# A change to a kernel

A Trainium2 kernel in raw Bass. Each change is traced through the code before it is run; then its result is given, and at the end why.

## The inputs

From the reference program:

~~~python
D_MODEL = 1024
BATCH = 1
SEQ = 512
DEPTH = 2
DEC_BATCH = 8
DEC_SEQ = 1
PAST_LEN = 1024
PAGE_SIZE = 128
N_HEADS = 16
HEAD_DIM = 64
KV_HEADS_A = 4
KV_HEADS_B = 2
G_A = N_HEADS // KV_HEADS_A
G_B = N_HEADS // KV_HEADS_B
IDX_HEADS = 8
IDX_DIM = 64
TOPK_MAX = 256
WINDOW = 128
Q_BLOCK = 128
N_BUCKETS = 32
MAX_DISTANCE = 128
D_FF = 4 * D_MODEL
ALPHA = (2 * DEPTH) ** 0.25
BETA = (8 * DEPTH) ** -0.25
N_A_LAYERS = (DEPTH + 1) // 2
N_B_LAYERS = DEPTH // 2
LN_EPS = 1e-5
NEG = -1e30
ATTN_SCALE = HEAD_DIM ** -0.5
IDX_SCALE = IDX_HEADS ** -0.5 * IDX_DIM ** -0.5
A_SIZES = [N_HEADS * HEAD_DIM, KV_HEADS_A * HEAD_DIM, KV_HEADS_A * HEAD_DIM, IDX_HEADS * IDX_DIM, IDX_DIM, IDX_HEADS]
A_IN = sum(A_SIZES)
A_SPLIT_POINTS = [int(c) for c in np.cumsum(A_SIZES)[:-1]]
B_SIZES = [N_HEADS * HEAD_DIM, KV_HEADS_B * HEAD_DIM, KV_HEADS_B * HEAD_DIM]
B_IN = sum(B_SIZES)
B_SPLIT_POINTS = [int(c) for c in np.cumsum(B_SIZES)[:-1]]
~~~

The reference program's inputs, by name, type and shape:

~~~text
x_prompt: float32 [1, 512, 1024]
x_sample: float32 [8, 1, 1024]
cache_k: float32 [1, 80, 128, 4, 64]
cache_v: float32 [1, 80, 128, 4, 64]
cache_idx_k: float32 [1, 80, 128, 64]
state_win_k: float32 [1, 8, 128, 2, 64]
state_win_v: float32 [1, 8, 128, 2, 64]
page_table: int32 [8, 8]
rel_bias_table: float32 [32, 16]
a_w_in: float32 [1, 1024, 2120]
a_w_out: float32 [1, 1024, 1024]
a_idx_ln_g: float32 [1, 64]
a_idx_ln_b: float32 [1, 64]
b_w_in: float32 [1, 1024, 1280]
b_w_out: float32 [1, 1024, 1024]
b_sink: float32 [1, 16]
ln1_g: float32 [2, 1024]
ln1_b: float32 [2, 1024]
ln2_g: float32 [2, 1024]
ln2_b: float32 [2, 1024]
mlp_w1: float32 [2, 1024, 4096]
mlp_w2: float32 [2, 4096, 1024]
~~~

## The kernel

This version passes the check below. Parts that the changes do not touch are left out, as marked.

~~~python
from contextlib import ExitStack
import math
import numpy as np
import concourse.bass as bass
from concourse import mybir
F32 = mybir.dt.float32
F32R = mybir.dt.float32r
I32 = mybir.dt.int32
ALU = mybir.AluOpType
ACT = mybir.ActivationFunctionType
AXX = mybir.AxisListType.X
P = 128
D = 1024
KT = D // P
SEQ, DB = 512, 8
TOK = SEQ + DB
TG = TOK // 2
NH, HD = 16, 64
PAST, PAGE = 1024, 128
NPG = PAST // PAGE
POOL_PAGES = 80
IDXH = 8
TOPK_P, TOPK_S = 128, 256
NB_, MAXD = 32, 128
ALPHA = (2 * 2) ** 0.25
NEG = -1e30
TAKEN = -3.0e38
EPS = 1e-5
QSCALE = HD ** -0.5
ISCALE = IDXH ** -0.5 * HD ** -0.5
QT = SEQ // P
NATW = HD + IDXH + 256
PAIRS = NH // 2
A_IN, A_OUT, MLP0, B_IN, B_OUT, MLP1, U_END = 0, 14, 22, 86, 96, 104, 168
CHUNKS = 4
SKEW = 768
# ... lines 37 to 49 stand in the diff
    return KV_PLACE[n], 16 * (NPG * len(mine) - by_sp), 16 * by_sp
def kv_before(n):
    return max([m + 1 for m in range(n) if KV_PLACE[m] == KV_PLACE[n]], default=0)
# ... lines 53 to 58 left out
        self.steps = []
# ... lines 60 to 64 left out
        self.n0 = 0
# ... lines 66 to 68 left out
def bucket(dist):
    n = np.maximum(np.asarray(dist), 0)
    exact = NB_ // 2
    nf = np.maximum(n, exact).astype(np.float32)
    large = exact + (np.log(nf / np.float32(exact)) / np.float32(math.log(MAXD / exact))
                     * np.float32(NB_ - exact)).astype(np.int32)
# ... lines 75 to 81 stand in the diff
    i, j = np.arange(P)[:, None], np.arange(P)[None, :]
    c[:, C_ID:C_ID + P] = np.eye(P)
    c[:, C_ONE:C_ONE + P] = 1.0 / D
    c[:, C_CAUS:C_CAUS + P] = np.where(j <= i, 0.0, NEG)
    dist = i + P - np.arange(2 * P)[None, :]
# ... lines 87 to 96 stand in the diff
        base = nc.sbuf_base
        usable = nc.sbuf_usable_end
        def place(name, shape, dt=F32, at=None):
            n = int(np.prod(shape[1:]))
            if at is None:
                at = words[0]
                words[0] += (n + 7) // 8 * 8
            off = (base + 31) // 32 * 32 + 4 * at
            assert off + 4 * n <= usable, (name, off + 4 * n, usable)
            return nc.alloc_sbuf_tensor_at(name, shape, dt, offset=off)
        def sem(name):
            return ctx.enter_context(nc.semaphore(name))
        UQ = place("UQ", [P, 14, TOK])
        YA = place("YA", [P, KT, TOK], at=6 * TOK)
# ... lines 111 to 113 left out
        XH = place("XH", [P, KT, TOK], F32R)
        XL = place("XL", [P, KT, TOK], F32R)
        KVR = place("KVR", [P, 3, NPG, 256], at=xw)
        BT = place("BT", [P, NH, 512], at=xw + 16640)
        KVB = place("KVB", [P, 4, NPG, 256], at=xw + 16640)
        VNEW = place("VNEW", [1, DB, 256], at=xw + 3 * 2048)
        hw = words[0]
        HH = place("HH", [P, KT, TOK], F32R)
# ... lines 122 to 127 stand in the diff
        OV = place("OV", [NH, DB, 256], at=hw + 4104 + 1032)
        KVI = place("KVI", [P, 2, NPG, 256], at=hw)
        MK = place("MK", [P, QT, 512], F32R, at=0)
        PD = place("PD", [P, 1025], at=hw + 4096)
        PDW = place("PDW", [P, P], at=hw + 7344)
        KW = place("KW", [P, DB, 129], at=hw + 6304)
        words[0] = xw + 16640 + NH * 512
# ... lines 135 to 137 left out
        rw = words[0]
        RL = place("RL", [P, TOK])
        S32 = place("S32", [P, TOK])
        PTD = place("PTD", [P, NPG, P], at=rw)
        NAT = place("NAT", [P, 5, NATW])
# ... lines 143 to 149 stand in the diff
        RS = place("RS", [P, 2, 512], at=ww + 1536)
        VW = place("VW", [P, DB, P], at=ww)
# ... lines 152 to 159 left out
        CST = place("CST", [P, C_END])
# ... lines 161 to 164 left out
        TREP = place("TREP", [NB_, P])
        LNP = place("LNP", [P, 4, 2, KT])
# ... lines 167 to 173 stand in the diff
        KST = place("KST", [P, 5, 6])
        KMV = place("KMV", [P, 5, 2])
        KSD = place("KSD", [P, 5])
        MX8 = place("MX8", [P, 8])
        MX = place("MX", [P, 3, 8])
        NMX = place("NMX", [P, 3, 8])
        SM = place("SM", [P, 3, 8])
        SKE = place("SKE", [P, 3, 8])
        DST = place("DST", [P, 4])
# ... lines 183 to 191 left out
        caus = CST[:, C_CAUS:C_CAUS + P]
        ohd = CH[:, 0:1025]
        ohw = CH[:, 1025:1025 + P]
        PS = ctx.enter_context(nc.psum_tensor("PS", [P, 8, 512], F32))
        PSF = PS[:].rearrange("p a b -> p (a b)")
# ... lines 197 to 199 left out
        cst_in = sem("cst_in")
        pt_in = sem("pt_in")
        raw_in = [sem("raw_in0"), sem("raw_in1")]
# ... lines 203 to 211 left out
        unit_done = sem("unit_done")
        ev_act, ev_dve = sem("ev_act"), sem("ev_dve")
# ... lines 214 to 218 left out
        kit_mm, kit_ev = sem("kit_mm"), sem("kit_ev")
        seq_mm, seq_ev = sem("seq_mm"), sem("seq_ev")
        is_mm, is_relu, is_acc = sem("is_mm"), sem("is_relu"), sem("is_acc")
# ... lines 222 to 229 stand in the diff
        dt_mm, dt_ev, do_mm, do_hi, do_lo = (sem("dt_mm"), sem("dt_ev"), sem("do_mm"),
                                             sem("do_hi"), sem("do_lo"))
# ... lines 232 to 265 left out
        def wait_place(eng, n):
            if n == 4:
                eng.wait_ge(ds_sum, 1)
            if n == 6:
                eng.wait_ge(unit_done, A_OUT)
            if kv_before(n):
                eng.wait_ge(kv_used, kv_before(n))
        turns_a = Turns(lambda t: (0, t + 1))
        turns_b = Turns(lambda t: (max(t - 1, 0), t + 1))
        turns_b.n0 = turns_a.N
        def quad_banks(j):
            return PS[:, j:j + 5:4, 0:TG]
        block = ctx.enter_context(nc.Block())
        @block.sync
        def _(sp):
            def load_unit(u, slot):
                sp.dma_start(WRAW[:, slot, :, :].rearrange("p k m -> p (k m)"),
                             io["wall"][bass.ds(u, 1), :, :].rearrange("o p n -> (o p) n")
                             ).then_inc(raw_in[slot], 16)
# ... lines 285 to 287 left out
            sp.dma_start(PT[:], io["pt"]).then_inc(pt_in, 16)
            for q in range(4):
                k = slice(2 * q, 2 * q + 2)
                sp.dma_start(WN[:, k, :], io["wn"][:, k, :]).then_inc(x_in[q], 16)
                sp.dma_start(X32[:, k, :], io["xT"][:, k, :]).then_inc(x_in[q], 16)
# ... lines 293 to 299 stand in the diff
            sp.wait_ge(pt_in, 16)
            with sp.Fori(4 - IDX_SP, 4) as c:
# ... lines 302 to 316 left out
            sp.wait_ge(ds_sum, 1)
# ... lines 318 to 326 left out
            sp.wait_ge(kv_used, KV_PLACE.index(3, 4) + 1)
# ... lines 328 to 340 left out
        def _(pool):
# ... lines 342 to 348 left out
            def low_part(u, slot):
                pool.wait_ge(hi_done, u + 1)
                nc.gpsimd.tensor_tensor(WLO[:, slot], WRAW[:, slot], WHI[:, slot].bitcast(F32),
                                        ALU.subtract).then_inc(lo_pool, 1)
# ... lines 353 to 393 left out
        def _(pe):
            def unit(u, slot, hi, lo, waits=None):
                for k in range(KT):
                    if waits and k in waits:
                        waits[k]()
                    for w, parts in ((WHI, (hi, lo)), (WLO, (hi,))):
                        for x in parts:
                            for g in range(2):
                                mm = pe.matmul(PS[:, 2 * slot + g, 0:TG], w[:, slot, k, :],
                                               x[:, k, TG * g:TG * g + TG],
                                               start=(k == 0 and w is WHI and x is hi),
                                               stop=(k == KT - 1 and w is WLO))
                mm.then_inc(unit_done, 1)
# ... lines 407 to 513 left out
            def prompt_attention(tn, ktile, vtile, between=None, masked=False):
                n0 = tn.n0
                def logits(i):
# ... lines 517 to 529 left out
                    for e, g, at in tn.heads_at(i):
                        r = slice(HD * e, HD * e + HD)
                        at += 1024 * (i % 2)
                        mm = pe.matmul(PSF[:, at:at + w],
# ... lines 534 to 537 left out
                def turn(i):
# ... lines 539 to 542 left out
                    for e, g, at in tn.heads_at(i):
                        for o in range(at, at + (hi - lo) * P, P):
                            mm = pe.transpose(PSF[:, 2048 + o:2048 + o + P],
                                              PB[:, i % 3, o:o + P], ident)
                    mm.then_inc(pt_mm, 1)
                def output(i):
                    t, p, pairs, lo, hi = tn.steps[i]
                    pe.wait_ge(pt_ev, n0 + i + 1)
                    if i >= 2:
                        pe.wait_ge(o_lo, n0 + i - 1)
                    w = (hi - lo) * P
                    for kb in range(hi - lo):
                        for e in range(2):
                            probs = PTB[:, i % 2, 512 * e:512 * e + pairs * w].rearrange(
                                "p (g w) -> p g w", w=w)
                            mm = pe.matmul(PS[HD * e:HD * e + HD, 6 + i % 2, 0:pairs * P],
# ... lines 559 to 561 left out
                    mm.then_inc(o_mm, 1)
# ... lines 563 to 575 left out
            for k in range(KT):
                if k % 2 == 0:
                    pe.wait_ge(x_in[k // 2], 32)
                for t in range(5):
                    m = P if t < QT else DB
                    mm = pe.matmul(PS[0:m, t, 0:NATW], X32[:, k, t * P:t * P + m], WN[:, k, :],
# ... lines 582 to 588 stand in the diff
            pe.wait_ge(nat_ev, 5)
# ... lines 590 to 595 stand in the diff
                    for t in range(QT):
                        pe.transpose(PS[:, 4, t * P:(t + 1) * P],
                                     KID[:, t, :, :].rearrange("p a d -> p (a d)"), ident)
                    pe.transpose(PS[:, 5, 0:DB], KID[0:DB, 4, :, :].rearrange("p a d -> p (a d)"),
                                 CST[0:DB, 0:DB])
                    pe.wait_ge(wd_ready, 1)
# ... lines 602 to 640 stand in the diff
                    pe.wait_ge(ev_act, i * 2 + (s - 1))
                    unit(None, s, XH, XL)
            pe.wait_ge(ev_act, A_OUT)
            pe.wait_ge(qb_ready, 1)
            pe.wait_ge(is_relu, len(items))
            for c0, c1 in spans:
                pe.matmul(PSF[:, c0:c1], TREP[:], ohd[:, c0:c1], start=True, stop=False)
# ... lines 648 to 666 stand in the diff
                             PD[:, k * P:(k + 1) * P], ident)
            pe.transpose(PS[0:1, 6, 0:P], PD[:, 1024:1025], ident).then_inc(dt_mm, 1)
            pe.wait_ge(dt_ev, 1)
            pe.wait_ge(vnew_in, 16 * DB)
            for b in range(DB):
# ... lines 672 to 675 left out
                for k in range(NPG):
                    mm = pe.matmul(o, PTD[:, k, rows], kv_place(n)[:, k, :], start=(k == 0),
                                   stop=False)
                mm.then_inc(kv_used, 1)
                pe.matmul(o, PNEW[0:1, rows], VNEW[0:1, b, :], start=False, stop=True
                          ).then_inc(ov_mm, 1)
            for b in range(DB):
                pe.wait_ge(ov_ev, b // 2 + 1)
                for gp in range(2):
                    c = (2 * b + gp) * NH
                    mm = pe.transpose(PS[:, 0, c:c + NH], OV[:, b, gp * P:(gp + 1) * P],
                                      CST[0:NH, 0:NH])
            mm.then_inc(do_mm, 1)
# ... lines 689 to 694 left out
            pe.wait_ge(o_lo, turns_a.N)
# ... lines 696 to 742 left out
        def _(act):
            def high_part(u, slot, static=True):
                if isinstance(u, int):
                    act.wait_ge(raw_in[slot], 16 * (u // 2 + 1))
                    if u >= 2:
                        act.wait_ge(unit_done, u - 1)
                nc.scalar.activation(WHI[:, slot], WRAW[:, slot], ACT.Copy).then_inc(hi_done, 1)
# ... lines 750 to 889 left out
            def prompt_attention(tn, sink, between=None):
                n0 = tn.n0
                def exps(i):
                    t, p, pairs, lo, hi = tn.steps[i]
                    act.wait_ge(smx, n0 + i + 1)
                    for j, (e, g, at) in enumerate(tn.heads_at(i)):
                        x = PB[:, i % 3, at:at + (hi - lo) * P]
                        ins = nc.scalar.activation(x, x, ACT.Exp, bias=NMX[:, i % 3, j:j + 1],
                                                   accum_out=SM[:, i % 3, j:j + 1])
                    if sink:
                        x = SKE[:, i % 3, 0:2 * pairs]
                        ins = nc.scalar.activation(x, x, ACT.Exp)
                    ins.then_inc(pexp, 1)
                def turned(i):
                    t, p, pairs, lo, hi = tn.steps[i]
                    w = pairs * (hi - lo) * P
                    act.wait_ge(pt_mm, n0 + i + 1)
                    if i >= 2:
                        act.wait_ge(o_mm, n0 + i - 1)
                    nc.scalar.activation(
                        PTB[:, i % 2, :].rearrange("p (e w) -> p e w", e=2)[:, :, 0:w],
                        PS[:, 4:6, 0:w], ACT.Copy).then_inc(pt_ev, 1)
                def out_high(i):
                    t, p, pairs, lo, hi = tn.steps[i]
                    act.wait_ge(o_mm, n0 + i + 1)
                    nc.scalar.activation(
                        XH[:, p:p + pairs, t * P:(t + 1) * P],
                        PS[:, 6 + i % 2, 0:pairs * P].rearrange("p (g q) -> p g q", q=P),
                        ACT.Copy).then_inc(o_hi, 1)
                exps(0)
                exps(1)
                if between:
                    between(-1)
                for i in range(tn.N + 1):
                    if i < tn.N:
                        turned(i)
                    if i + 2 < tn.N:
                        exps(i + 2)
                    if between:
                        between(i)
                    if i >= 1:
                        out_high(i - 1)
# ... lines 932 to 946 left out
                                 ).then_inc(seq_ev, 1)
            act.wait_ge(kstat, 1)
# ... lines 949 to 964 stand in the diff
                    nc.scalar.activation(UQ[:, u, :].rearrange("p (g t) -> p g t", g=2),
                                         banks(u % 2), ACT.Copy).then_inc(ev_act, 1)
                else:
                    nc.scalar.activation(UQ[:, u, :].rearrange("p (g t) -> p g t", g=2),
                                         banks(u % 2), ACT.Copy, scale=QSCALE
                                         ).then_inc(ev_act, 1)
                if u == 2:
                    act.wait_ge(kit_mm, 1)
                    nc.scalar.activation(KIT[:, 0:512], PS[:, 4, :], ACT.Copy
# ... lines 974 to 985 stand in the diff
                    i0 = 32 * (u - STATIC_UNITS + 4)
                    act.dma_start(bass.AP(tensor=bskew.tensor, offset=i0 * (NH * SKEW + 1),
# ... lines 988 to 990 left out
                                  ).then_inc(toe_skew, 16)
            def query_evac(i, s):
# ... lines 993 to 1004 stand in the diff
                high_part(A_OUT + s, s)
            act.wait_ge(nat_ev, 5)
            act.dma_start(io["vp"], NAT[:, 0:QT, HD + IDXH:NATW]).then_inc(outs, 16)
            act.dma_start(io["vs"], NAT[0:DB, 4, HD + IDXH:NATW]).then_inc(outs, 16)
            act.wait_ge(kid, 1)
            act.dma_start(io["kip"], KID[:, 0:QT, 0, :]).then_inc(outs, 16)
            act.dma_start(io["kis"], KID[0:DB, 4, 0, :]).then_inc(outs, 16)
# ... lines 1012 to 1018 stand in the diff
                                 ACT.Copy)
            nc.scalar.activation(PNEW[:], PS[0:1, 6, 0:P], ACT.Copy).then_inc(dt_ev, 1)
            for q in range(4):
                act.wait_ge(ov_mm, 2 * q + 2)
                nc.scalar.activation(OV[:, 2 * q:2 * q + 2, :].rearrange("p b n -> p (b n)"),
                                     PS[0:NH, 4 + q, :], ACT.Copy).then_inc(ov_ev, 1)
            act.wait_ge(do_mm, 1)
            for gp in range(2):
                for e in range(2):
                    r = slice(HD * e, HD * e + HD)
                    src = PS[r, 0, 0:2 * P].rearrange("p (b g j) -> p g j b", b=DB, g=2)
# ... lines 1030 to 1036 left out
            for j in range(4):
                act.wait_ge(unit_done, B_IN + j + 1)
                nc.scalar.activation(UQ[:, 4 + j, :].rearrange("p (g t) -> p g t", g=2),
                                     quad_banks(j), ACT.Copy,
                                     scale=QSCALE if j >= 2 else 1.0).then_inc(ev_act, 1)
            def query_units(i0, i1):
                with act.Fori(i0, i1) as i:
                    for s in range(2):
                        act.wait_ge(unit_done, i * 2 + (B_IN + s + 1))
                        nc.scalar.activation(
                            UQ[:, bass.ds(i * 2 + (4 + s), 1), :].rearrange(
                                "p o (g t) -> p (o g) t", g=2),
                            banks(s), ACT.Copy, scale=QSCALE).then_inc(ev_act, 1)
                        act.wait_ge(raw_in[s], (i + (B_IN // 2 + 2)) * 16)
# ... lines 1051 to 1061 left out
            def sample_b(i):
                if i == -1:
                    act.wait_ge(d_mx, 2)
                    nc.scalar.activation(DST[:, 3:4], SND[:], ACT.Exp, bias=DST[:, 1:2])
                    nc.scalar.activation(PDW[:], PS[:, 6, 0:P], ACT.Exp, bias=DST[:, 1:2],
                                         accum_out=DST[:, 2:3]).then_inc(d_exp, 1)
# ... lines 1068 to 1088 left out
        def _(dve):
            V = nc.vector
            count = [0]
            def after(ins):
                count[0] += 1
                ins.then_inc(own, 1)
                dve.wait_ge(own, count[0])
            def low_part(u, slot):
                if isinstance(u, int):
                    dve.wait_ge(hi_done, u + 1)
                V.tensor_tensor(WLO[:, slot], WRAW[:, slot], WHI[:, slot].bitcast(F32),
                                ALU.subtract).then_inc(lo_dve, 1)
# ... lines 1101 to 1155 left out
            def last_units(n, b, ev, residual, nxt):
# ... lines 1157 to 1163 left out
                def shift(k0, k1):
                    y = YA[:, k0:k1, :]
                    mp = MP[:].rearrange("p (o t) -> p o t", o=1).broadcast_to([P, k1 - k0, TOK])
                    if residual:
                        ins = V.scalar_tensor_tensor(out=y, in0=X32[:, k0:k1, :],
                                                     scalar=float(ALPHA), in1=mp,
                                                     op0=ALU.mult, op1=ALU.subtract)
                    else:
                        ins = V.tensor_tensor(y, y, mp, ALU.subtract)
                    ins.then_inc(pre_done, 1)
                def tile(k, pre):
                    dve.wait_ge(unit_done, b + k + 1)
                    dve.wait_ge(pre_done, 4 * n + pre)
                    ya = halves(YA[:, k, :])
                    V.tensor_tensor(ya, ya, banks(k % 2), ALU.add).then_inc(ev_dve, 1)
# ... lines 1179 to 1337 left out
            def prompt_attention(tn, sink, between=None):
                n0 = tn.n0
                def softmax_in(i):
# ... lines 1341 to 1347 left out
                    for j, (e, g, at) in enumerate(tn.heads_at(i)):
# ... lines 1349 to 1352 left out
                        ins = V.tensor_tensor_reduce(out=PB[:, i % 3, at:at + w],
# ... lines 1354 to 1356 left out
                                                     accum_out=MX[:, i % 3, j:j + 1])
# ... lines 1358 to 1378 left out
                def out_low(i):
                    t, p, pairs, lo, hi = tn.steps[i]
                    dve.wait_ge(o_hi, n0 + i + 1)
# ... lines 1382 to 1403 left out
                dve.wait_ge(x_in[q], 32)
            V.tensor_tensor(XL[:], X32[:], XH[:].bitcast(F32), ALU.subtract).then_inc(x_lo, 1)
# ... lines 1406 to 1412 stand in the diff
                            CST[0:DB, C_WD:C_WD + HD].rearrange("p (b h) -> p b h", b=DB),
                            ALU.mult).then_inc(wd_ready, 1)
# ... lines 1415 to 1433 left out
            def sample_queries():
                dve.wait_ge(kit_ev, 2)
                dve.wait_ge(idx_in, 16 * NPG * (8 - IDX_SP))
                dve.wait_ge(idx_sp, 16 * NPG * IDX_SP)
                for half in range(2):
                    r = slice(HD * half, HD * half + HD)
                    ins = V.tensor_copy(
                        IK[r, :, 1024:1025],
                        KIT[r, SEQ:TOK].rearrange("p (c s) -> p c s", s=2)[:, :, half:half + 1])
                ins.then_inc(ikn_ready, 1)
                dve.wait_ge(z_qb, 1)
                dve.wait_ge(ev_act, 4)
                qv = QB[:, 0:320].rearrange("p (c x) -> p c x", x=80)
                for half in range(2):
                    for par in range(2):
                        src = UQ[HD * par:HD * par + HD, 0:4, SEQ:TOK].rearrange(
                            "p f (c s) -> p c s f", s=2)
                        ins = V.tensor_copy(qv[HD * half:HD * half + HD, :, 8 * half + par:
                                               8 * half + par + 8:2][:, :, 0:4], src[:, :, half, :])
                ins.then_inc(qib_ready, 1)
# ... lines 1454 to 1475 stand in the diff
                if h == 0:
                    ins = V.tensor_scalar(SC[:, t - 1, 0:w], RS[:, n % 2, 0:w], wi, None, ALU.mult)
                else:
                    ins = V.scalar_tensor_tensor(out=SC[:, t - 1, 0:w], in0=RS[:, n % 2, 0:w],
# ... lines 1480 to 1483 left out
            for t in range(1, QT):
                V.tensor_scalar(SC[:, t - 1, 0:t * P], SC[:, t - 1, 0:t * P], float(ISCALE), None,
                                ALU.mult)
# ... lines 1487 to 1493 stand in the diff
            for gp in range(2):
                for e in range(2):
                    r = slice(HD * e, HD * e + HD)
                    o = gp * 136 + 4 * e
# ... lines 1498 to 1508 stand in the diff
            def sample_normalise(n, probs, sink):
                dve.wait_ge(d_exp, n)
                if sink:
                    after(V.tensor_tensor(DST[:, 2:3], DST[:, 2:3], DST[:, 3:4], ALU.add))
                after(V.reciprocal(DST[:, 2:3], DST[:, 2:3]))
# ... lines 1514 to 1525 stand in the diff
                    r = slice(HD * e, HD * e + HD)
                    src = PS[r, 0, 0:2 * P].rearrange("p (b g j) -> p g j b", b=DB, g=2)
                    m, h = slice(4 * gp, 4 * gp + 4), 8 * gp + 4 * e
# ... lines 1529 to 1542 stand in the diff
                with dve.Fori(i0, i1) as i:
                    for s in range(2):
# ... lines 1545 to 1547 left out
            dve.wait_ge(ev_act, A_OUT + 1)
# ... lines 1549 to 1552 left out
            dve.wait_ge(ev_act, A_OUT + 10)
# ... lines 1554 to 1560 left out
            dve.wait_ge(bwin, NH)
            def sample_b(i):
# ... lines 1563 to 1566 left out
                if i == 2:
                    dve.wait_ge(do_hi, 2)
                    for e in range(2):
                        r = slice(HD * e, HD * e + HD)
                        src = PS[r, 7, 0:P].rearrange("p (b j) -> p j b", b=DB)
                        ins = V.tensor_tensor(XL[r, :, SEQ:TOK], src[:, 8 * e:8 * e + 8, :],
# ... lines 1573 to 1582 left out
def kernel(**inputs):
# ... lines 1584 to 1603 left out
    parts += [w_unit_list(wb, tiles(1024, 2) + q_b),
              w_unit_list(a["b_w_out"][0][np.concatenate(q_b)], tiles(0, 8))]
# ... lines 1606 to 1611 stand in the diff
    arrays = {
        "xT": x.T.reshape(KT, P, TOK).transpose(1, 0, 2),
# ... lines 1614 to 1621 left out
        "trep": np.tile(a["rel_bias_table"], (1, DB)),
# ... lines 1623 to 1625 left out
        "snd": np.tile(a["b_sink"][0], DB).reshape(P, 1),
        "swk": a["state_win_k"][0].reshape(DB, P, P).transpose(2, 0, 1),
# ... lines 1628 to 1633 stand in the diff
                  "wksT": (P, DB, P), "wvs": (P, DB, P)}
    nc = bacc.Bacc("TRN2", target_bir_lowering=False, num_devices=1)
    io, feeds = {}, {}
    for n, v in arrays.items():
        feeds[n] = np.ascontiguousarray(v)
        io[n] = nc.dram_tensor(n, v.shape, mybir.dt.from_np(v.dtype), kind="ExternalInput").ap()
    for n, s in out_shapes.items():
        io[n] = nc.dram_tensor(n, s, F32, kind="ExternalOutput").ap()
# ... lines 1642 to 1653 left out
~~~

## The check

Each version is built for the chip and then run in the instruction-level simulator with its race detector on. The run must end, and the outputs must be finite and agree with the reference within bounds. A version can fail by a data race, a semaphore race, a deadlock, NaN or inf, wrong values, a read of memory that it has not written, or a refusal by the build. The simulator fills memory that was never written with NaN and refuses most reads of bytes that still belong to an earlier tile. The race detector takes semaphore waits and drains, with what follows from them, as order. Queue order serves between TensorE's matmuls and transposes, except in the row-tile case below; on another engine it does not order a compute instruction's write after an earlier compute instruction's read, whatever the distance. It also counts as data races, when nothing orders them, two engines on one PSUM bank and 32-partition quadrant, reads included; two matmuls from different row tiles of one tiling mode into one bank and quadrant; and two Pool instructions in which different Q7 cores both read or both write the same 16 partitions, the cores being counted from each operand's start partition. A wait on an engine's compute instruction covers its earlier compute instructions. Most reads of SBUF or PSUM bytes last written under another tensor's name are refused, padding included.

## Change 1, to the kernel above

~~~diff
--- before.py
+++ after.py
@@ -37,13 +37,13 @@
 POOL_LO = (8, 16)
 LO_SKIP = POOL_LO[1] - POOL_LO[0]
 KV_PLACE = (0, 1, 2, 3, 7, 8, 4, 5, 6, 7, 8, 4, 5, 3, 6, 7)
-EARLY_ROUNDS = 17
-TOP_STEPS = 9
-EARLY_TOP = 6
+DIGITS, STEPS = 8, 3
+STEP = (128.0 / 2048, 8.0 / 2048, 1.0 / 2048)
+SLOT_OF = (0, 1, 2, 3, 4, 5, 6, 7, 9, 10, 11)
 SP_FROM = (0, 0, 8, 8, 8, 6) + 10 * (5,)
 IDX_SP = 2
 LAST_SLOTS, FIRST_SLOTS = (2, 3, 0, 1), (4, 5, 2, 3)
-STATIC_UNITS = 10
+STATIC_UNITS = 12
 def kv_wait(n):
     mine = [m for m in range(n + 1) if KV_PLACE[m] == KV_PLACE[n]]
     by_sp = sum(NPG - SP_FROM[m] for m in mine)
@@ -75,7 +75,7 @@
     return np.where(n < exact, n, np.minimum(large, NB_ - 1))
 def one_hot(dist):
     return (np.arange(NB_)[:, None] == bucket(dist)[None, :]).astype(np.float32)
-C_ID, C_ONE, C_CAUS, C_WIN, C_WD, C_REP, C_END = 0, 128, 256, 384, 640, 704, 832
+C_ID, C_ONE, C_CAUS, C_WIN, C_WD, C_BLK, C_END = 0, 128, 256, 384, 640, 704, 832
 H_SEQ, H_DEC, H_WIN, H_END = 0, 640, 640 + 1025, 640 + 1025 + 128
 def constants():
     c = np.zeros((P, C_END), np.float32)
@@ -87,10 +87,22 @@
     c[:, C_WIN:C_WIN + 2 * P] = np.where((dist >= 0) & (dist < P), 0.0, NEG)
     for b in range(DB):
         c[b, C_WD + 8 * b:C_WD + 8 * b + 8] = 1.0
-        c[b, C_REP + NH * b:C_REP + NH * b + NH] = 1.0
+        c[NH * b + 1:NH * b + NH, C_BLK + NH * b:C_BLK + NH * b + NH] = 1.0
     h = np.concatenate([one_hot(511 - np.arange(640)), one_hot(PAST - np.arange(PAST + 1)),
                         one_hot(P - 1 - np.arange(P))], axis=1)
     return c, np.ascontiguousarray(h)
+def digit_steps():
+    h = np.tile(np.arange(NH, dtype=np.uint64), DB)
+    first = h << 28
+    first = np.where(h >= 8, first ^ 0x80000000, first ^ 0xFFFFFFFF)
+    first[h == 0] = 0
+    cols = [first] + [h << (28 - 4 * r) for r in range(1, DIGITS)]
+    steps = np.zeros((P, 16), np.uint32)
+    steps[:, 0:DIGITS] = np.stack(cols, 1).astype(np.uint32)
+    steps[:, DIGITS:DIGITS + STEPS] = np.stack(
+        [(h.astype(np.float32) * np.float32(w)) for w in STEP], 1).view(np.uint32)
+    order = np.tile((PAST + 1 - np.arange(PAST + 1, dtype=np.float32)) / 2048, (P, 1))
+    return steps.view(np.float32), order.astype(np.float32)
 def program(nc, io):
     with ExitStack() as ctx:
         words = [0]
@@ -122,6 +134,7 @@
         HL = place("HL", [P, KT, TOK], F32R)
         IK = place("IK", [P, 4, 1025], at=hw)
         SR = place("SR", [HD, 1025], at=hw + 4104)
+        ORD = place("ORD", [P, 1025], at=hw + 4104)
         QB = place("QB", [P, 2176], at=hw + 4104 + 1032)
         PB = place("PB", [P, 3, 1024], at=hw)
         PTB = place("PTB", [P, 2, 1024], at=hw + 3072)
@@ -143,7 +156,8 @@
         kw = words[0]
         KID = place("KID", [P, 5, 2, HD])
         KIT = place("KIT", [P, TOK])
-        DS = place("DS", [DB, 1025])
+        DS = place("DS", [P, 1025])
+        MSK = place("MSK", [P, 1025], at=rw)
         ww = words[0]
         WN = place("WN", [P, KT, NATW])
         SC = place("SC", [P, 3, 512], at=ww)
@@ -167,7 +181,13 @@
         IGB = place("IGB", [P, 2, HD])
         SNK = place("SNK", [P, NH])
         SND = place("SND", [P, 1])
-        WB = place("WB", [HD, DB])
+        WB = place("WB", [HD, P])
+        HSB = place("HSB", [P, 16], I32, at=words[0])
+        HSF = place("HSF", [P, 16])
+        TB = place("TB", [P, 4], I32, at=words[0])
+        TF = place("TF", [P, 4])
+        CNT = place("CNT", [P, 1])
+        IND = place("IND", [P, 1])
         WD = place("WD", [DB, HD])
         PT = place("PT", [1, 64], I32)
         EPSC = place("EPSC", [P, 1])
@@ -222,8 +242,9 @@
         qib_ready, ikn_ready = sem("qib_ready"), sem("ikn_ready")
         ds_mm, ds_relu, ds_sum = sem("ds_mm"), sem("ds_relu"), sem("ds_sum")
         ds_ev = sem("ds_ev")
+        r_ind, r_dig, ord_in = sem("r_ind"), sem("r_dig"), sem("ord_in")
         wd_ready, wb_mm, wb_ev = sem("wd_ready"), sem("wb_mm"), sem("wb_ev")
-        top_p, top_s = sem("top_p"), sem("top_s")
+        top_p = sem("top_p")
         qb_ready = sem("qb_ready")
         kv_used = sem("kv_used")
         dl_mm, d_mx, d_exp, d_p = sem("dl_mm"), sem("d_mx"), sem("d_exp"), sem("d_p")
@@ -293,7 +314,7 @@
             for dst, src in ((CST[:], io["cst"]), (CH[:], io["csth"][:, 640:]),
                              (CHS[:], io["csth"][:, 0:640]), (TAB[:], io["table"]),
                              (TREP[:], io["trep"]), (LNP[:], io["lnp"]), (IGB[:], io["igb"]),
-                             (SNK[:], io["snk"]), (SND[:], io["snd"])):
+                             (SNK[:], io["snk"]), (SND[:], io["snd"]), (HSF[:], io["hst"])):
                 sp.dma_start(dst, src).then_inc(cst_in, 16)
             load_unit(0, 0)
             load_unit(1, 1)
@@ -582,7 +603,7 @@
                                    start=(k == 0), stop=(k == KT - 1))
                     if k == KT - 1:
                         mm.then_inc(nat_mm, 1)
-            pe.wait_ge(cst_in, 16 * 9)
+            pe.wait_ge(cst_in, 16 * 10)
             pe.matmul(PS[0:16, 6, 0:512], TAB[:], CHS[:, 0:512], start=True, stop=True)
             pe.matmul(PS[0:16, 7, 0:P], TAB[:], CHS[:, 512:640], start=True, stop=True
                       ).then_inc(seq_mm, 1)
@@ -590,6 +611,33 @@
             pe.wait_ge(x_lo, 1)
             items = [(t, h) for t in range(1, QT) for h in range(IDXH)]
             spans = ((0, 512), (512, 1024), (1024, 1025))
+            def index_scores():
+                pe.wait_ge(kit_ev, 2)
+                pe.wait_ge(wb_ev, 1)
+                pe.wait_ge(ev_act, 4)
+                for n, (t, h) in enumerate(items):
+                    if n >= 4:
+                        pe.wait_ge(is_relu, n - 3)
+                    r = slice(HD * (h % 2), HD * (h % 2) + HD)
+                    pe.matmul(PS[:, 4 + n % 4, 0:(t + 1) * P],
+                              UQ[r, h // 2, t * P:(t + 1) * P], KIT[r, 0:(t + 1) * P],
+                              start=True, stop=True).then_inc(is_mm, 1)
+            def sample_scores():
+                pe.wait_ge(is_relu, len(items))
+                pe.wait_ge(qib_ready, 1)
+                pe.wait_ge(ikn_ready, 1)
+                for c0, c1 in spans:
+                    for c in range(4):
+                        mm = pe.matmul(PSF[0:HD, 2048 + c0:2048 + c1],
+                                       QB[:, HD * c:HD * c + HD], IK[:, c, c0:c1],
+                                       start=(c == 0), stop=(c == 3))
+                    mm.then_inc(ds_mm, 1)
+            def digit(slot):
+                if slot in SLOT_OF:
+                    r = SLOT_OF.index(slot)
+                    pe.wait_ge(r_ind, r + 1)
+                    pe.matmul(PS[:, 7, r:r + 1], CST[:, C_BLK:C_BLK + P], IND[:],
+                              start=True, stop=True).then_inc(r_dig, 1)
             for u in range(STATIC_UNITS):
                 if u == 2:
                     pe.wait_ge(kid, 1)
@@ -602,39 +650,19 @@
                     pe.wait_ge(seq_ev, 1)
                     pe.transpose(PS[0:HD, 6, 0:DB], WD[:], CST[0:DB, 0:DB]).then_inc(kit_mm, 1)
                 if u == 5:
-                    pe.wait_ge(kit_ev, 2)
-                    pe.wait_ge(wb_ev, 1)
-                    pe.wait_ge(qib_ready, 1)
-                    pe.wait_ge(ikn_ready, 1)
-                    for c0, c1 in spans:
-                        for c in range(4):
-                            mm = pe.matmul(PSF[0:HD, 2048 + c0:2048 + c1],
-                                           QB[:, HD * c:HD * c + HD], IK[:, c, c0:c1],
-                                           start=(c == 0), stop=(c == 3))
-                        mm.then_inc(ds_mm, 1)
+                    index_scores()
+                    sample_scores()
                 if u == 6:
                     for n, (c0, c1) in enumerate(spans):
                         pe.wait_ge(ds_relu, n + 1)
-                        mm = pe.matmul(PSF[0:DB, 2048 + c0:2048 + c1], WB[:], SR[:, c0:c1],
+                        mm = pe.matmul(PSF[:, 2048 + c0:2048 + c1], WB[:], SR[:, c0:c1],
                                        start=True, stop=True)
                     mm.then_inc(ds_sum, 1)
-                if u >= STATIC_UNITS - 3:
-                    n0 = IDXH * (u - STATIC_UNITS + 3)
-                    for n in range(n0, n0 + IDXH):
-                        t, h = items[n]
-                        if n == 0:
-                            pe.wait_ge(ds_ev, 1)
-                            pe.wait_ge(ev_act, 4)
-                        if n >= 4:
-                            pe.wait_ge(is_relu, n - 3)
-                        r = slice(HD * (h % 2), HD * (h % 2) + HD)
-                        pe.matmul(PS[:, 4 + n % 4, 0:(t + 1) * P],
-                                  UQ[r, h // 2, t * P:(t + 1) * P], KIT[r, 0:(t + 1) * P],
-                                  start=True, stop=True).then_inc(is_mm, 1)
                 wait_lo(u)
                 if u >= 2:
                     pe.wait_ge(ev_act, u - 1)
-                unit(u, u % 2, XH, XL)
+                slot = 2 * (u - 6)
+                unit(u, u % 2, XH, XL, {0: lambda: digit(slot), 4: lambda: digit(slot + 1)})
             with pe.Fori(STATIC_UNITS // 2, A_OUT // 2) as i:
                 for s in range(2):
                     pe.wait_ge(lo_pool, i * 2 + (s + 1 - POOL_LO[0]))
@@ -648,19 +676,16 @@
             for b in range(DB):
                 wait_kv(b)
                 for gp in range(2):
+                    end = b == DB - 1 and gp == 1
                     q = QB[:, (2 * b + gp) * P:(2 * b + gp + 1) * P]
                     for half in range(2):
                         mm = pe.matmul(PSF[:, 512 * half:512 * half + 512], q,
                                        kv_place(b)[:, 4 * half:4 * half + 4, gp * P:(gp + 1) * P],
-                                       start=False, stop=False)
-                    pe.matmul(PSF[:, 1024:1025], q, UQ[:, 4 + gp, SEQ + b:SEQ + b + 1],
-                              start=False, stop=False)
+                                       start=False, stop=end)
+                    last = pe.matmul(PSF[:, 1024:1025], q, UQ[:, 4 + gp, SEQ + b:SEQ + b + 1],
+                                     start=False, stop=end)
                 mm.then_inc(kv_used, 1)
-            pe.wait_ge(top_s, 1)
-            for c0, c1 in spans:
-                mm = pe.matmul(PSF[:, c0:c1], CST[0:DB, C_REP:C_REP + P], DS[:, c0:c1],
-                               start=False, stop=True)
-            mm.then_inc(dl_mm, 1)
+            last.then_inc(dl_mm, 1)
             pe.wait_ge(d_p, 1)
             for k in range(NPG):
                 pe.transpose(PS[:, 4 + k // 4, (k % 4) * P:(k % 4 + 1) * P],
@@ -949,16 +974,23 @@
             nc.scalar.activation(KSD[:], KMV[:, :, 1], ACT.Sqrt, bias=EPSC[:]).then_inc(ksd, 1)
             items = [(t, h) for t in range(1, QT) for h in range(IDXH)]
             for u in range(STATIC_UNITS):
-                if u >= STATIC_UNITS - 3:
-                    n0 = IDXH * (u - STATIC_UNITS + 3)
-                    for n in range(n0, n0 + IDXH):
-                        t, h = items[n]
+                if u == 5:
+                    for n, (t, h) in enumerate(items):
                         act.wait_ge(is_mm, n + 1)
                         if n >= 2:
                             act.wait_ge(is_acc, n - 1)
                         nc.scalar.activation(RS[:, n % 2, 0:(t + 1) * P],
                                              PS[:, 4 + n % 4, 0:(t + 1) * P], ACT.Relu
                                              ).then_inc(is_relu, 1)
+                    for n, (c0, c1) in enumerate(((0, 512), (512, 1024), (1024, 1025))):
+                        act.wait_ge(ds_mm, n + 1)
+                        nc.scalar.activation(SR[:, c0:c1], PSF[0:HD, 2048 + c0:2048 + c1],
+                                             ACT.Relu).then_inc(ds_relu, 1)
+                if u == 6:
+                    act.wait_ge(ds_sum, 1)
+                    nc.scalar.activation(DS[:], PSF[:, 2048:2048 + 1025], ACT.Copy,
+                                         scale=float(ISCALE)).then_inc(ds_ev, 1)
+                    act.dma_start(ORD[:], io["ord"]).then_inc(ord_in, 16)
                 act.wait_ge(unit_done, u + 1)
                 high_part(u + 2, u % 2)
                 if u < 6:
@@ -974,12 +1006,10 @@
                                          ).then_inc(kit_ev, 1)
                     nc.scalar.activation(KIT[:, 512:520], PS[:, 5, 0:DB], ACT.Copy
                                          ).then_inc(kit_ev, 1)
-                    nc.scalar.activation(WB[:], PS[0:HD, 6, 0:DB], ACT.Copy).then_inc(wb_ev, 1)
-                if u == 4:
-                    for n, (c0, c1) in enumerate(((0, 512), (512, 1024), (1024, 1025))):
-                        act.wait_ge(ds_mm, n + 1)
-                        nc.scalar.activation(SR[:, c0:c1], PSF[0:HD, 2048 + c0:2048 + c1],
-                                             ACT.Relu).then_inc(ds_relu, 1)
+                    nc.scalar.activation(
+                        WB[:].rearrange("p (b h) -> p b h", b=DB),
+                        PS[0:HD, 6, 0:DB].rearrange("p (b o) -> p b o", o=1).broadcast_to(
+                            [HD, DB, NH]), ACT.Copy).then_inc(wb_ev, 1)
                 if u >= STATIC_UNITS - 4:
                     if u == STATIC_UNITS - 4:
                         act.wait_ge(toe_out, 16)
@@ -993,12 +1023,6 @@
                 nc.scalar.activation(
                     UQ[:, bass.ds(i * 2 + s, 1), :].rearrange("p o (g t) -> p (o g) t", g=2),
                     banks(s), ACT.Copy, scale=QSCALE).then_inc(ev_act, 1)
-            with act.Fori(STATIC_UNITS // 2, A_OUT // 2 - 1) as i:
-                for s in range(2):
-                    act.wait_ge(unit_done, i * 2 + (s + 1))
-                    act.wait_ge(raw_in[s], (i + 2) * 16)
-                    high_part(None, s)
-                    query_evac(i, s)
             for s in range(2):
                 act.wait_ge(unit_done, A_OUT - 2 + s + 1)
                 query_evac(A_OUT // 2 - 1, s)
@@ -1012,7 +1036,7 @@
             act.wait_ge(ev_act, 6)
             act.dma_start(io["kT"], UQ[:, 4:6, :]).then_inc(outs, 16)
             act.wait_ge(d_mx, 1)
-            nc.scalar.activation(PD[:], PSF[:, 0:1025], ACT.Exp, bias=DST[:, 1:2],
+            nc.scalar.activation(PD[:], PD[:], ACT.Exp, bias=DST[:, 1:2],
                                  accum_out=DST[:, 2:3]).then_inc(d_exp, 1)
             act.wait_ge(dt_mm, 1)
             nc.scalar.activation(PTD[:].rearrange("p k r -> p (k r)"), PSF[:, 2048:2048 + 1024],
@@ -1406,7 +1430,7 @@
             for u in range(2):
                 low_part(u, u)
             dve.wait_ge(nat_ev, 5)
-            dve.wait_ge(cst_in, 16 * 9)
+            dve.wait_ge(cst_in, 16 * 10)
             V.tensor_copy(IDR[:], ident).then_inc(idr_ready, 1)
             V.tensor_tensor(WD[:].rearrange("p (b h) -> p b h", b=DB),
                             NAT[0:DB, 4:5, HD:HD + IDXH].broadcast_to([DB, DB, IDXH]),
@@ -1454,22 +1478,17 @@
             items = [(t, h) for t in range(1, QT) for h in range(IDXH)]
             for u in range(2, 6):
                 low_part(u, u % 2)
-            sample_queries()
-            low_part(6, 0)
-            low_part(7, 1)
             def take_rounds(sc, rows, rounds):
                 for _ in range(rounds):
                     after(V.max(MX8[0:rows, :], sc))
                     after(V.match_replace(sc, MX8[0:rows, :], sc, TAKEN))
             def to_mask(sc, mask):
                 return V.tensor_scalar(mask, sc, -2.0e38, NEG, ALU.is_gt, ALU.mult)
-            dve.wait_ge(ds_sum, 1)
-            V.tensor_scalar(DS[:], PSF[0:DB, 2048:2048 + 1025], float(ISCALE), None, ALU.mult
-                            ).then_inc(ds_ev, 1)
-            dve.wait_ge(ds_ev, 1)
             for n, (t, h) in enumerate(items):
-                if n % IDXH == 0:
-                    take_rounds(DS[:], DB, 3)
+                if n == 8:
+                    low_part(6, 0)
+                if n == 16:
+                    sample_queries()
                 dve.wait_ge(is_relu, n + 1)
                 w = (t + 1) * P
                 wi = NAT[:, t, HD + h:HD + h + 1]
@@ -1487,7 +1506,64 @@
                 d = SC[:, t - 1, t * P:(t + 1) * P]
                 after(V.scalar_tensor_tensor(out=d, in0=d, scalar=float(ISCALE), in1=caus,
                                              op0=ALU.mult, op1=ALU.add))
-            take_rounds(DS[:], DB, EARLY_ROUNDS - 9)
+            V.tensor_copy(MK[:, 0, 0:P], caus).then_inc(top_p, 1)
+            left = [(t, i) for t in range(1, QT) for i in range(TOPK_P // 8)]
+            def prompt_rounds(count):
+                for _ in range(min(count, len(left))):
+                    t, i = left.pop(0)
+                    sc = SC[:, t - 1, 0:(t + 1) * P]
+                    take_rounds(sc, P, 1)
+                    if i == TOPK_P // 8 - 1:
+                        to_mask(sc, MK[:, t, 0:(t + 1) * P]).then_inc(top_p, 1)
+            def count_from(src, junk, r, threshold):
+                after(V.tensor_scalar(junk, src, threshold, None, ALU.is_ge, ALU.add,
+                                      accum_out=CNT[:]))
+                V.tensor_scalar(IND[:], CNT[:], TOPK_S - 0.5, None, ALU.is_ge).then_inc(r_ind, 1)
+            prompt_rounds(16)
+            prompt_rounds(4)
+            low_part(7, 1)
+            prompt_rounds(2)
+            dve.wait_ge(ds_ev, 1)
+            for r in range(DIGITS):
+                if r:
+                    after(V.tensor_tensor(TB[:, 1:2], TB[:, 0:1], HSB[:, r:r + 1], ALU.bitwise_xor))
+                count_from(DS[:], MSK[:], r, TF[:, 1:2] if r else HSF[:, 0:1])
+                prompt_rounds(1)
+                dve.wait_ge(r_dig, r + 1)
+                after(V.tensor_copy(TB[:, 2:3], PS[:, 7, r:r + 1]))
+                if r == 0:
+                    after(V.tensor_scalar(TB[:, 2:3], TB[:, 2:3], 28, None,
+                                          ALU.logical_shift_left))
+                    after(V.tensor_scalar(TB[:, 3:4], TB[:, 2:3], 31, 1, ALU.arith_shift_right,
+                                          ALU.logical_shift_right))
+                    after(V.scalar_tensor_tensor(out=TB[:, 0:1], in0=TB[:, 3:4], scalar=-1,
+                                                 in1=TB[:, 2:3], op0=ALU.bitwise_xor,
+                                                 op1=ALU.bitwise_xor))
+                else:
+                    after(V.scalar_tensor_tensor(out=TB[:, 0:1], in0=TB[:, 2:3],
+                                                 scalar=28 - 4 * r, in1=TB[:, 0:1],
+                                                 op0=ALU.logical_shift_left,
+                                                 op1=ALU.bitwise_xor))
+            dve.wait_ge(ord_in, 16)
+            after(V.scalar_tensor_tensor(out=MSK[:], in0=DS[:], scalar=TF[:, 0:1], in1=ORD[:],
+                                         op0=ALU.is_equal, op1=ALU.mult))
+            after(V.scalar_tensor_tensor(out=MSK[:], in0=DS[:], scalar=TF[:, 0:1], in1=MSK[:],
+                                         op0=ALU.is_gt, op1=ALU.add))
+            for i in range(STEPS):
+                r = DIGITS + i
+                if i:
+                    after(V.tensor_tensor(TF[:, 1:2], TF[:, 0:1], HSF[:, r:r + 1], ALU.add))
+                count_from(MSK[:], DS[:], r, TF[:, 1:2] if i else HSF[:, r:r + 1])
+                prompt_rounds(1)
+                dve.wait_ge(r_dig, r + 1)
+                if i:
+                    after(V.scalar_tensor_tensor(out=TF[:, 0:1], in0=PS[:, 7, r:r + 1],
+                                                 scalar=STEP[i], in1=TF[:, 0:1], op0=ALU.mult,
+                                                 op1=ALU.add))
+                else:
+                    after(V.tensor_scalar(TF[:, 0:1], PS[:, 7, r:r + 1], STEP[0], None, ALU.mult))
+            after(V.tensor_scalar(MSK[:], MSK[:], TF[:, 0:1], NEG, ALU.is_lt, ALU.mult))
+            prompt_rounds(5)
             dve.wait_ge(ev_act, A_OUT)
             dve.wait_ge(z_qb, 2)
             qv = QB[:].rearrange("p (b x) -> p b x", x=272)
@@ -1498,11 +1574,15 @@
                     src = UQ[r, 6 + 4 * gp:10 + 4 * gp, SEQ:TOK].rearrange("p j b -> p b j")
                     ins = V.tensor_copy(qv[r, :, o:o + 4], src)
             ins.then_inc(qb_ready, 1)
-            take_rounds(DS[:], DB, TOPK_S // 8 - EARLY_ROUNDS)
-            to_mask(DS[:], DS[:]).then_inc(top_s, 1)
+            prompt_rounds(len(left))
             def sample_max(n, logits, sink):
                 dve.wait_ge(dl_mm, n)
-                after(V.tensor_reduce(DST[:, 0:1], logits, AXX, ALU.max))
+                if n == 1:
+                    after(V.tensor_tensor_reduce(out=PD[:], in0=logits, in1=MSK[:], scale=1.0,
+                                                 scalar=TAKEN, op0=ALU.add, op1=ALU.max,
+                                                 accum_out=DST[:, 0:1]))
+                else:
+                    after(V.tensor_reduce(DST[:, 0:1], logits, AXX, ALU.max))
                 if sink:
                     after(V.tensor_tensor(DST[:, 0:1], DST[:, 0:1], SND[:], ALU.max))
                 V.tensor_scalar(DST[:, 1:2], DST[:, 0:1], -1.0, None, ALU.mult).then_inc(d_mx, 1)
@@ -1514,12 +1594,6 @@
                 V.tensor_scalar(probs, probs, DST[:, 2:3], None, ALU.mult).then_inc(d_p, 1)
             sample_max(1, PSF[:, 0:1025], False)
             sample_normalise(1, PD[:], False)
-            V.tensor_copy(MK[:, 0, 0:P], caus).then_inc(top_p, 1)
-            for t in range(1, QT - 1):
-                sc = SC[:, t - 1, 0:(t + 1) * P]
-                take_rounds(sc, P, TOPK_P // 8)
-                to_mask(sc, MK[:, t, 0:(t + 1) * P]).then_inc(top_p, 1)
-            take_rounds(SC[:, QT - 2, :], P, EARLY_TOP)
             dve.wait_ge(do_hi, 1)
             for gp in range(2):
                 for e in range(2):
@@ -1529,14 +1603,7 @@
                     ins = V.tensor_tensor(XL[r, m, SEQ:TOK], src[:, gp, h:h + 4, :],
                                           XH[r, m, SEQ:TOK].bitcast(F32), ALU.subtract)
             ins.then_inc(do_lo, 1)
-            def last_top(i):
-                sc = SC[:, QT - 2, :]
-                rounds = TOPK_P // 8 - EARLY_TOP
-                if 0 <= i < TOP_STEPS:
-                    take_rounds(sc, P, (i + 1) * rounds // TOP_STEPS - i * rounds // TOP_STEPS)
-                if i == TOP_STEPS - 1:
-                    to_mask(sc, MK[:, QT - 1, :]).then_inc(top_p, 1)
-            prompt_attention(turns_a, False, last_top)
+            prompt_attention(turns_a, False)
             last_units(0, A_OUT, 0, True, MLP0)
             mlp(1, MLP0, 8, B_IN)
             def low_parts(i0, i1):
@@ -1606,6 +1673,7 @@
     parts += mlp_units(1) + [np.zeros((2, P, D), np.float32)]
     x = np.concatenate([a["x_prompt"][0], a["x_sample"][:, 0]], axis=0)
     cst, csth = constants()
+    hst, order = digit_steps()
     ck = a["cache_k"][0].reshape(POOL_PAGES, PAGE, 2, P).transpose(0, 3, 2, 1)
     lnp = np.stack([np.stack([a[n][l].reshape(KT, P).T for n in (f"ln{i}_g", f"ln{i}_b")], 1)
                     for l in range(2) for i in (1, 2)], 1)
@@ -1628,6 +1696,8 @@
         "swv": a["state_win_v"][0].reshape(DB, P, P),
         "cst": cst,
         "csth": csth,
+        "hst": hst,
+        "ord": order,
     }
     out_shapes = {"yT": (P, KT, TOK), "kT": (P, 2, TOK), "vp": (P, QT, 256), "vs": (DB, 256),
                   "kip": (P, QT, HD), "kis": (DB, HD), "wkT": (P, P), "wv": (P, P),
~~~

### Trace

1. The hunks, in order.
- Constants: `DIGITS`, `STEPS`, `STEP`, `SLOT_OF` replace the round counts; `STATIC_UNITS` goes from 10 to 12.
- `C_REP` becomes `C_BLK`; `digit_steps()` builds `hst` and `ord`.
- `ORD` [128,1025] at `hw + 4104`, the address of `SR`.
- `DS` grows to 128 partitions; `MSK` [128,1025] at `rw`.
- `WB` [64,128]; `HSB`/`HSF` and `TB`/`TF` alias pairs; `CNT`, `IND`.
- Semaphores `r_ind`, `r_dig`, `ord_in` added, `top_s` removed.
- SP loads `HSF`; both `cst_in` waits become 160.
- PE: `index_scores` and `sample_scores` at u=5, `ds_sum` over 128 partitions, `digit` matmuls into bank 7 inside units 6 to 11.
- PE logits: the mask matmul goes; `dl_mm` moves to `last`.
- ACT: both relu loops at u=5, the `DS` copy and the `ORD` DMA at u=6, broadcast `WB`, one `Fori` removed, Exp in place on `PD`.
- DVE: reordered item loop, radix search, `tensor_tensor_reduce` into `PD`, `last_top` removed.
- Host: feeds `hst`, `ord`.

2. Counts and space. The constant list holds ten DMAs, 160, which matches both waits. ACT static units 0 to 11 plus `query_evac` for 12 and 13 give `ev_act` 14 = `A_OUT`; the removed `Fori` would run from 6 to 6. Its `raw_in` waits now come from `high_part` with an integer unit. Slots `2*(u-6)` run 0 to 11; `SLOT_OF` skips 8 and yields 11 rounds = 8 + 3. SBUF grows by about 120 + 16 + 8 + 8 + 8 words, since `DS` took 1025 words on every partition already.

3. Can the new order deadlock? At u=5 PE item n waits `is_relu` n-3, ACT item n waits `is_acc` n-1, and DVE waits `is_relu` n+1.
- `low_part(5)` needs `hi_done` 6, issued at ACT u=3.
- `low_part(6, 0)` at n=8 needs `hi_done` 7, issued at ACT u=4, before the relu loop.
- `sample_queries` at n=16 needs `kit_ev` 2, `ev_act` 4 and the page DMAs; `idx_sp` comes before SP's wait on `ds_sum`.
- `low_part(7, 1)` needs `hi_done` 8, issued at ACT u=5 after `unit_done` 6. Unit 5 needs only `qib_ready` and low part 5. It precedes the radix loop, so unit 7 has its weights.
- `digit(0)` in unit 6 waits `r_ind` 1, which needs `ds_ev`; ACT issues that at u=6 on `ds_sum`, before its wait on `unit_done` 7.
- Units 8 to 11 take low parts from Pool (`POOL_LO`), and each `low_part` there waits on `hi_done`.

No cycle appears in the printed lines.

4. PSUM banks. `sample_scores` writes banks 4 to 6 after `is_relu` 24. `ds_sum` span n overwrites bank 4+n after `ds_relu` n+1, while ACT may read only a later bank. The `DS` copy reads banks 4 to 6 while digits use bank 7. PE writes column r+1 after `r_ind` r+2, which follows DVE's `after(...)` read of column r. ACT's last bank 7 read, item 23, lies under `is_relu` 24. Items n and n+4 share a bank and the same row tile, separated by the `is_relu` wait. Every pairing closes on a named wait.

5. Aliased names. `HSB` and `HSF` share one address: `place("HSB", ..., at=words[0])` does not advance `words`, so `HSF` lands there. SP writes under `HSF`. At r=1 DVE runs `V.tensor_tensor(TB[:, 1:2], TB[:, 0:1], HSB[:, r:r + 1], ALU.bitwise_xor)`, reading bytes whose last writer used the name `HSF`. `count_from` then reads `TF[:, 1:2]`, last written as `TB`. The check refuses most reads of bytes last written under another tensor's name, and no printed line writes `HSB` at all. If the build accepts the program and nothing fires earlier, this read is met on every schedule. At r=0 only `HSF[:, 0:1]` and `TB` elements written as `TB` are read, so the refusal comes at r=1.

6. What comes before r=1? The `ORD` DMA at ACT u=6. `ORD` starts at `hw + 4104` with 1025 words, ending at 5129, below `QB` at 5136, so it overlays `SR` exactly. PE's reads of `SR` lie under `ds_sum`, and `act.wait_ge(ds_sum, 1)` precedes the DMA. ACT's own relu writes of `SR` precede `ds_relu`, which PE waited on before `ds_sum`. This overlay is ordered.

7. `MSK` at `rw` covers `RL`, `S32` and `PTD` (1040 words against 1025). It is first written at r=0 as junk output. `RL` and `S32` are used in left-out lines, so their first use cannot be traced. `PTD` is written after `dt_mm`, which follows `d_p`, which follows the `after` on the last read of `MSK`. Nothing printed conflicts here.

8. `MK` is placed at `at=0`, over `UQ`: 4 × 512 = 2048 words, covering `UQ` units 0 to 3 (2080 words). The write `V.tensor_copy(MK[:, 0, 0:P], caus)` now comes right after the item loop. PE's reads of `UQ[r, h // 2]` lie under `is_mm` 24, then `is_relu` 24, which DVE waits on at n=23. DVE's own read of `UQ[.., 0:4, SEQ:TOK]` in `sample_queries` at n=16 is an earlier read on the same engine. The `after(...)` on the causal add stands between them, and a wait on an engine's compute instruction covers its earlier compute instructions. `to_mask` into `MK[:, 1]` follows more such waits. The move is safe.

9. Same-engine neighbours on DVE. `IND` is written without `after`; PE reads it under `r_ind`. The next write of `IND` follows `r_dig`. The next write of `CNT` follows the `after` calls in `prompt_rounds(1)`; `left` starts at 48, loses 22, then 11, then 5, leaving 10, so each round has a real wait. The write of `DS` as junk in the `STEPS` loop follows the `after` on the `is_gt` read. `SC` overlays `WN`, whose PE reads lie under `nat_ev` 5.

10. `PD` at `hw + 4096` spans words 4096 to 5121 and overlaps the last words of `IK` (0 to 4100) and most of `ORD`. DVE now writes it after `dl_mm` 1, long after its own `after`-guarded read of `ORD`. ACT's in-place Exp waits `d_mx`. `QB` at 5136 is untouched. These accesses come after step 5 in any case.

11. Build legality. `tensor_scalar` with `accum_out` has an fp32 `CNT`. Bit operations run on int32 tensors; the Trainium skill, "DVE: scalar operands, raw-bit mode, write accounting and state across instructions", describes logical shifts and XOR as exact in raw-bit mode with immediates taken as raw 32-bit patterns. How the builder treats `scalar=-1`, or `None` as second scalar beside `ALU.add`, the Trainium skill does not say. Each DVE instruction has at most one PSUM input, and the operands of the new two-input ones all start at partition 0. `act.dma_start(ORD...)` is fp32 to fp32, with no cast.

12. Weighing. No race or deadlock shows in the printed lines before the radix loop. The first certain fault is at digit r=1, where `HSB[:, 1:2]` is read although only `HSF` has written those bytes; `TF[:, 1:2]` follows one instruction later. A build refusal of the new integer operations is possible and would come earlier, but no printed line establishes it. The forecast is a refused read of bytes held under another tensor's name.

Verdict before the run: it reads memory that it has not written, or goes out of bounds (chance of passing: 6 in 100).

### Result

The version read memory that it had not written, or went out of bounds.

~~~text
RuntimeError: Attempt to read data for sbuf tensor HSB_107 (id: 64) accessed memory that's potentially conflicting with
  - HSF_108 (line 118, 
~~~

## Trying a fix

Step 5 found this fault: `HSB_107` is the integer name read at r=1, and `HSF_108` is the name that the load wrote. The message is cut after "line 118,". `TB` and `TF` repeat the slip. Each pair needs one tensor and a bitcast view.

~~~diff
--- before.py
+++ after.py
@@ -183,8 +183,8 @@
         SND = place("SND", [P, 1])
         WB = place("WB", [HD, P])
-        HSB = place("HSB", [P, 16], I32, at=words[0])
         HSF = place("HSF", [P, 16])
-        TB = place("TB", [P, 4], I32, at=words[0])
+        HSB = HSF[:].bitcast(I32)
         TF = place("TF", [P, 4])
+        TB = TF[:].bitcast(I32)
         CNT = place("CNT", [P, 1])
         IND = place("IND", [P, 1])
~~~

`HSB` and `TB` become integer views of `HSF` and `TF`, so both types reach the bytes under one name, and the space total stays the same. Slicing a bitcast view should build, as other views are sliced. The first fault hid the later digits, the tie steps, the in-place Exp and the later mask writes into `MK`. Their printed waits hold, but the left-out users of `RL` and `S32` remain a risk. Chance of passing: 70 in 100.

The patched version passed the check.

The run confirms that both views build when sliced, and that the later digits, the tie steps, the in-place Exp and the mask writes raise nothing in the simulator; the patched version was not run on a chip. Addresses, instructions and waits are the same as before, so the patch only quiets the check. It gives up nothing of the change. No run tested the `TF` hunk alone.

## Why change 1 failed

The deciding rule comes from the check's statement and the message: most reads of bytes last written under another tensor's name are refused, and this one was. The kernel before the change had neither pair, so no printed line there read one tensor's bytes through a second name.

The code settles that only the checker objects: the bytes hold the intended `hst` patterns, and `dve.wait_ge(cst_in, 16 * 10)` orders the load before the read.

The trace in hindsight. The trace reached the real cause, and step 5 decided it; its second alias is absent from the patched version.

Step 6 goes too far in "it overlays `SR` exactly": the word ranges match, but `SR` has 64 partitions and `ORD` has 128, so on the upper 64 partitions `ORD` lies over no part of `SR`. The fault does not turn on this. Step 3 is too narrow in "Unit 5 needs only `qib_ready` and low part 5": `index_scores` and `sample_scores` come before that unit on PE, and they also wait on `is_relu` 24 and `ikn_ready`. The DVE work behind those waits precedes `low_part(7, 1)`, so the step's conclusion stands.

Step 11's doubt is settled: the build accepted `scalar=-1` and the `None` scalar. The patched version keeps the overlays of steps 6 to 10, so the simulator raised nothing there. Step 7 left the uses of `RL` and `S32` open, and the run shows no conflict with them.

To carry over. When a change needs the same bytes as fp32 and int32, check whether it declares a second tensor at the same address, and for each read name the tensor that last wrote those bytes. Under this check a read through a `bitcast` view of the tensor that wrote the bytes is accepted, and most reads through another tensor's name are refused. Two tensors may share an address, as `SR` and `ORD` do, when each is written under its own name before it is read, with no write under the other name between, and the accesses of one are ordered before the writes of the other.
